# A change to a kernel

A Trainium2 kernel in Tile. Each change is traced through the code before it is run; then its result is given, and at the end why.

## The inputs

From the reference program:

~~~python
D_MODEL = 2048
BATCH = 1
SEQ = 1024
DEPTH = 1
DEC_BATCH = 8
DEC_SEQ = 8
PAST_LEN = 8192
PAGE_SIZE = 128
D_A = D_MODEL // 2
HEAD_A = 64
N_HEADS_A = D_A // HEAD_A
LORA_W = 64
LORA_A = 64
D_B = D_MODEL // 4
POOL_WINDOWS = (2, 4, 8, 16)
N_POOL = len(POOL_WINDOWS)
POOL_GC = D_B // N_POOL
POOL_BUF = max(POOL_WINDOWS) - 1
D_C = D_MODEL - D_A - D_B
N_GROUPS_C = 4
GC = D_C // N_GROUPS_C
CHUNK = 128
SHIFT_W = 3 * D_A + LORA_W + LORA_A
SPLIT_SIZES = (SHIFT_W, D_A, D_B, D_B, D_C, D_C, D_C)
SPLIT_IDX = tuple(int(i) for i in np.cumsum(SPLIT_SIZES)[:-1])
D_IN = sum(SPLIT_SIZES)
EPS = 1e-6
GN_EPS = HEAD_A * 1e-5
LN_EPS = 1e-5
kernel_name = "hybrid_rwkv7_pool_chunkgate_decode_step"
F32 = jnp.float32
_first_inputs = setup_inputs
_narrow_inputs = setup_inputs
~~~

The reference program's inputs, by name, type and shape:

~~~text
x_prompt: float32 [1, 1024, 2048]
x_sample: float32 [8, 8, 2048]
state_shift: float32 [1, 8, 3200]
state_wkv: float32 [1, 8, 16, 64, 64]
state_pool: float32 [1, 8, 15, 512]
norm_g: float32 [1, 2048]
final_norm_g: float32 [2048]
w_in: float32 [1, 2048, 6784]
shift_mu: float32 [1, 3200]
w0: float32 [1, 1024]
w_up: float32 [1, 64, 1024]
a0: float32 [1, 1024]
a_up: float32 [1, 64, 1024]
k_k: float32 [1, 1024]
k_a: float32 [1, 1024]
r_k: float32 [1, 16, 64]
lnx_g: float32 [1, 1024]
lnx_b: float32 [1, 1024]
pool_w: float32 [1, 4, 128, 128]
pool_scale: float32 [1, 512]
gmlp_ln_g: float32 [1, 512]
gmlp_ws: float32 [1, 4, 128, 128]
gmlp_b: float32 [1, 4, 128]
w_out: float32 [1, 2048, 2048]
~~~

## The kernel

This version passes the check below. Parts that the changes do not touch are left out, as marked.

~~~python
import math
from contextlib import ExitStack
import concourse.bass as bass
import concourse.tile as tile
from concourse import mybir
from concourse.masks import make_identity
from concourse._compat import with_exitstack
F32 = mybir.dt.float32
F32R = mybir.dt.float32r
BF16 = mybir.dt.bfloat16
AF = mybir.ActivationFunctionType
ALU = mybir.AluOpType
AX = mybir.AxisListType
PSUM = bass.MemoryType.PSUM
DRAM = bass.MemoryType.DRAM
P = 128
DM = 2048
NK = DM // P
SEQ = 1024
BLK = 512
UN = 256
ND = 64
NB = 8
TD = 8
DIN = 6784
SHW = 3200
CT_SH = SHW // P
HC = 0.5 * math.exp(-0.5)
EPS = 1e-6
GN_EPS = 64 * 1e-5
# ... lines 31 to 37 stand in the diff
    ap = ap.unsqueeze(axis)
    shape = list(ap.shape)
    shape[axis] = n
    return ap.broadcast_to(shape)
@with_exitstack
def tile_trunk(
    ctx: ExitStack,
    tc: tile.TileContext,
    x_prompt, x_sample, state_shift, state_wkv, state_pool, norm_g, final_norm_g, w_in,
    shift_mu, w0, w_up, a0, a_up, k_k, k_a, r_k, lnx_g, lnx_b, pool_w, pool_scale,
    gmlp_ln_g, gmlp_ws, gmlp_b, w_out,
    y_prompt, y_sample, p_shift, p_wkv, p_pool, s_shift, s_wkv, s_pool, s_chunk_v,
):
    nc = tc.nc
    sync, act_e, dve, pool_e, pe = nc.sync, nc.scalar, nc.vector, nc.gpsimd, nc.tensor
    const = ctx.enter_context(tc.tile_pool(name="const", bufs=1))
    actp = ctx.enter_context(tc.tile_pool(name="actp", bufs=1))
    wp = ctx.enter_context(tc.tile_pool(name="wp", bufs=3))
# ... lines 56 to 59 left out
    drb = ctx.enter_context(tc.tile_pool(name="drb", bufs=2, space=DRAM))
    catd = [drp.tile([NK, P, T], F32, name=f"cat{b}") for b, T in ((0, BLK + ND), (1, BLK))]
    xd = [drp.tile([5, 2, XS], F32, name=f"xd{i}") for i in range(2)]
# ... lines 63 to 67 left out
    maskD = ctile([P, 3, 64], "maskD")
# ... lines 69 to 80 left out
    stT = ctile([P, CT_SH, NB], "stT")
    sS = ctile([P, NB, CT_SH], "sS")
    poolT = ctile([P, 4, 120], "poolT")
    ucar = ctile([P, 4, 15], "ucar")
    sUp = ctile([P, 4, NB, 15], "sUp")
# ... lines 86 to 93 left out
    def norm_scale(pool, x, n):
# ... lines 95 to 100 left out
        pool_e.tensor_scalar(ss[:n], ss[:n], 1.0 / DM, EPS, op0=ALU.mult, op1=ALU.add)
        pool_e.tensor_tensor(ss[:n], ss[:n], neghalf[:n, 0:1], op=ALU.pow)
        return ss
    def norm_apply(x, n, ss, gb):
        dve.scalar_tensor_tensor(x[:n], x[:n], ss[:n], gb[:n], op0=ALU.mult, op1=ALU.mult)
# ... lines 106 to 119 left out
    wcount = [0]
    def wload(src):
        raw = wp.tile([P, BLK + ND], F32, tag="raw", name="raw", bufs=4)
        sync.dma_start(raw[:, :512].rearrange("p (k c) -> p k c", c=src.shape[2]), src)
        return raw
    def whigh(raw, keep=None):
        whi = keep[0] if keep else wp.tile([P, 512], F32R, tag="whi", name="whi", bufs=5)
        act_e.copy(whi, raw[:, :512])
        return whi
    def wlow(raw, whi, eng=None, keep=None):
        wlo = keep[1] if keep else wp.tile([P, 512], F32R, tag="wlo", name="wlo", bufs=5)
        wcount[0] += 1
        eng = eng or (pool_e if wcount[0] % 4 else dve)
        eng.tensor_sub(wlo, raw[:, :512], whi.bitcast(F32))
        return wlo
    def wsplit(src, keep=None):
        raw = wload(src)
        whi = whigh(raw, keep)
        return whi, wlow(raw, whi, None, keep)
    def w_src(i):
        ct, kh = ORDER[i // 4], i % 4
        return w_in[0, kh * 512:(kh + 1) * 512, ct * P:(ct + 1) * P].rearrange("(k p) c -> p k c", p=P)
    class Feed:
        def __init__(self):
            self.raws, self.his, self.parts, self.i = {}, {}, {}, 0
# ... lines 145 to 150 left out
                self.his[i] = whigh(self.raws[i])
        def low(self, i, eng=None):
            self.high(i)
            if i in self.raws and i not in self.parts:
                self.parts[i] = self.his[i], wlow(self.raws[i], self.his[i], eng)
        def piece(self):
            i = self.i
            for j in range(i, i + LS):
                self.low(j)
            self.i += 1
            return self.parts[i]
        def ahead(self, step):
            if step == 0:
                self.high(self.i - 1 + LS)
            elif step == 2:
# ... lines 166 to 172 stand in the diff
        xl = lo[k // 4][:, kk, t0:t1]
        wh = whi[:, kk * P:(kk + 1) * P]
# ... lines 175 to 181 stand in the diff
    def dense(b, ct, hi, lo, feed, part=None):
        assert ORDER[feed.i // 4] == ct
        spans = ((0, UN), (UN, BLK + ND)) if b == 0 else ((0, BLK),)
        ps = [part or psd_tile()] + [psd_tile() for _ in spans[1:]]
        todo = list(zip(spans, ps))[1 if part else 0:]
        steps = 0
        for kh in range(4):
# ... lines 189 to 199 stand in the diff
        return [ps[0][:, :UN], ps[0][:, UN:]]
    MU, W0, A0, KK, KA, RK, LG, LB, PS, GG = 0, 25, 33, 41, 49, 57, 65, 73, 81, 85
    HW0, HA0, HKA, OMHKA, HKK, NKK, HLG, HLB = range(8)
    hi, lo = h1 = act_tiles(0)
    with tc.tile_pool(name="prep", bufs=2) as pp, tc.tile_pool(name="setup", bufs=1) as sp, tc.manual_schedule():
        gb = pp.tile([P, DM], F32, name="gb", bufs=1)
        x5, n5, ss5 = [], [P] * 4 + [ND], []
        for tt, n in enumerate(n5):
            x = pp.tile([P, DM], F32, tag="x", name="x", bufs=5)
# ... lines 209 to 213 left out
            x5.append(x)
# ... lines 215 to 236 left out
        def scale(tt):
            ss5.append(norm_scale(pp, x5[tt], n5[tt]))
        def apply(tt, eng):
            x, n, ss = x5[tt], n5[tt], ss5[tt]
            w = DM if eng is dve else 1024
            dve.scalar_tensor_tensor(x[:n, :w], x[:n, :w], ss[:n], gb[:n, :w], op0=ALU.mult, op1=ALU.mult)
            if w < DM:
                pool_e.tensor_scalar(x[:n, w:], x[:n, w:], ss[:n], None, op0=ALU.mult)
                pool_e.tensor_tensor(x[:n, w:], x[:n, w:], gb[:n, w:], op=ALU.mult)
        def spread(tt, js=range(4)):
            t = slice(tt * P, tt * P + n5[tt])
            for j in js:
                pool, tag = ((pss, "s"), (psd, "d"))[(4 * tt + j) % 2]
                split_rows(x5[tt], n5[tt], pool, tag, j, hi[j][:, :, t], lo[j][:, :, t])
# ... lines 251 to 270 left out
        for k in range(0, 4):
            dense_k(part, hi, lo, k, feed.parts[0], 0, UN)
        for k in range(4, 8):
            dense_k(part, hi, lo, k, feed.parts[1], 0, UN)
        spread(4)
        for k in range(8, 12):
            dense_k(part, hi, lo, k, feed.parts[2], 0, UN)
        for k in range(12, 16):
            dense_k(part, hi, lo, k, feed.parts[3], 0, UN)
        both_halves(f_bm8, [8], bm8, "b")
        both_halves(f_maskA, [64], maskA, "a")
        for s in range(3):
            pool_e.tensor_tensor(
                maskD[:, s, :].rearrange("p (b t) -> p b t", b=8),
                maskP[:, s, :].rearrange("p (b t) -> p b t", b=8),
                bc(bm8, 2, 8), op=ALU.mult)
# ... lines 287 to 298 left out
        pool_e.iota(rcnt, pattern=[[0, 4], [1, 16]], base=1, channel_multiplier=0, allow_small_or_imprecise_dtypes=True)
# ... lines 300 to 339 left out
        for g in range(4):
            dve.tensor_tensor(
                wsD[:, g, :].rearrange("p (b t) -> p b t", b=8),
                bc(pt5[0:64, g * 8:(g + 1) * 8], 1, 8), bc(bm8[0:64], 2, 8), op=ALU.mult)
        def ts(out, in_, s1, s2, o0=ALU.mult, o1=ALU.add):
# ... lines 345 to 350 left out
        ts(der[:, HKK], pcol[:, KK:KK + 8], 0.5, 0.0)
        ts(der[:, NKK], pcol[:, KK:KK + 8], -1.0, 0.0)
# ... lines 353 to 357 left out
    def loader(src, T, hi, lo, pool=None):
        def load(k):
            if pool is None:
                raw = wp.tile([P, BLK + ND], F32, tag="raw", name="raw", bufs=4)
# ... lines 362 to 364 left out
            h_, l_ = hi[k // 4][:, k % 4, :T], lo[k // 4][:, k % 4, :T]
# ... lines 366 to 368 left out
    def gate(ps, n, sl):
        act_e.activation(sl[:, :n], ps[:, :n], AF.Tanh, scale=0.5)
        dve.scalar_tensor_tensor(sl[:, :n], sl[:, :n], 1.0, ps[:, :n], op0=ALU.add, op1=ALU.mult)
    def shift_evac(wk, b, ct, ps, xs, u):
# ... lines 373 to 375 left out
        st(xs[:, 1:UN], ps[u][:, 0:UN - 1], mu, xs[:, 1:UN], o1=ALU.add)
        before = ps[0][:, UN - 1:UN] if u else carry[:, ct:ct + 1]
        st(xs[:, 0:1], before, mu, xs[:, 0:1], o1=ALU.add)
        if n > UN:
            xd_ = xs[:, UN:].rearrange("p (b t) -> p b t", b=NB)
            pd = ps[1][:, UN:].rearrange("p (b t) -> p b t", b=NB)
            st(xd_[:, :, 1:8], pd[:, :, 0:7], mu, xd_[:, :, 1:8], o1=ALU.add)
            st(xd_[:, :, 0], stT[:, ct, :], mu, xd_[:, :, 0], o1=ALU.add)
# ... lines 384 to 386 left out
    def st(out, in0, s, in1, o0=ALU.mult, o1=ALU.mult, eng=None):
        (eng or dve).scalar_tensor_tensor(out, in0, s, in1, op0=o0, op1=o1)
    xcount = [0]
    def rwkv_unit(wk, b, p, u, lora, lw, got, pair_ops):
        dec = b == 0 and u == 1
        rs = [slice(0, 64), slice(64, P)]
        hs = [(0, rs[0], rs[1]), (1, rs[1], rs[0])]
        nch = 5 if dec else 4
        n = nch * 64
        col = lambda base: pcol[:, base + p:base + p + 1]
        dcol = lambda i: der[:, i, p:p + 1]
        c3 = lambda ap: ap[:, :n].rearrange("p (c t) -> p c t", t=64)
        (Q2, XB), lw = pair_ops[u], lw[u]
        xr, xk = got["xr", u], got["xk", u]
# ... lines 401 to 404 left out
        def pair(ap):
            return ap[:, :UN].rearrange("p (c t) -> p c t", t=64)
        def decv(ap):
            return ap[:, UN:UN + ND].rearrange("p (b t) -> p b t", t=8)
        def flat(ap):
            return ap.rearrange("p c t -> p (c t)")
        def ps_s(name):
            return pss.tile([P, 512], F32, tag="s", name=name)
        sq, sqh = tmp("sq"), tmpr("sqh")
        act_e.activation(sq[:, :n], xk[:, :n], AF.Square, scale=col(KK))
        act_e.activation(sqh[:, :n], xk[:, :n], AF.Square, scale=col(KK))
        zw, za = ps_s("zw"), ps_s("za")
        pe.matmul(zw[:, :n], lhsT=lora[0][:, 0, :], rhs=lw[0][:, :n], start=True, stop=False)
        pe.matmul(za[:, :n], lhsT=lora[0][:, 1, :], rhs=lw[1][:, :n], start=True, stop=False)
        pe.matmul(zw[:, :n], lhsT=lora[1][0:64, 0, :], rhs=lw[0][0:64, :n], start=False, stop=True)
        pe.matmul(za[:, :n], lhsT=lora[1][64:128, 1, :], rhs=lw[1][64:128, :n], start=False, stop=True)
        D = wk.tile([P, 4 * 65 + 72], F32, tag="D", name="D")
        Dp = D[:, :260].rearrange("p (c t) -> p c t", t=65)
        Dd = D[:, 260:].rearrange("p (b t) -> p b t", t=9)
# ... lines 424 to 451 stand in the diff
        pool_e.tensor_copy(DC, Dp[:, :, 64])
        if dec:
            DCd = wk.tile([P, NB], F32, tag="DCd", name="DCd", bufs=2)
            pool_e.tensor_copy(DCd, Dd[:, :, 8])
        def recip(c):
# ... lines 457 to 492 stand in the diff
                for h, r, _ in hs:
                    pe.matmul(gps[h][:, c % 4 * P:(c % 4 + 1) * P], lhsT=BE[r, c, h:h + 2, :].rearrange("p a s -> p (a s)"),
                              rhs=KG[r, c, h].rearrange("p a s -> p (a s)"), start=True, stop=True)
        def gview(gps, h, cv):
            w = cv.stop - cv.start
            return gps[h][:, :w * P].rearrange("p (w a t) -> p w a t", w=w, a=2)
        def gmask_n(gps, cv, m):
            for h, r, e in hs:
                dve.tensor_tensor(N[r, cv], gview(gps, h, cv)[r, :, h], bc(m[r, 0], 1, cv.stop - cv.start), op=ALU.mult)
        def gmask_q(gps, cv, m, h):
            r = rs[h]
            dve.tensor_tensor(Q2[r, cv, h, 1 - h], gview(gps, h, cv)[r, :, 1 - h], bc(m[r, 1], 1, cv.stop - cv.start), op=ALU.mult)
        def gmask_k(gps, cv, m, h):
# ... lines 506 to 545 stand in the diff
                m = nch - 2 if not odd else 2
# ... lines 547 to 582 stand in the diff
            tv = Tu[:U, :r * e].rearrange("p (a e) -> p a e", e=e)
            pool_e.tensor_tensor(tv, bc(Xu[:U, 0:r, r], 2, e), bc(Nu[:U, r, r + 1:16], 1, r), op=ALU.mult)
            pool_e.tensor_tensor(Xu[:U, 0:r, r + 1:16], Xu[:U, 0:r, r + 1:16], tv, op=ALU.add)
            if dec and r == 7:
                zp = ps_s("zp")
                for bb in range(NB):
                    pe.transpose(zp[:, bb * 64:(bb + 1) * 64], sti[:, bb].rearrange("p h j -> p (h j)"), ident[:64, :64])
                Zd = wk.tile([P, NB, 64], F32, tag="Zd", name="Zd", bufs=2)
            if dec and r == 9:
                act_e.copy(Zd.rearrange("p b i -> p (b i)"), zp)
            if dec and r == 13:
                t1 = ps_s("t1")
                for bb in range(NB):
# ... lines 596 to 617 stand in the diff
        dve.transpose(flat(XT), flat(X))
        def mm32(lhs, rhs, nm, o0=0, m=64, k0=0, k=64):
            q = ps_s(nm)
            qv = q[:, :nch * 32].rearrange("p (c t) -> p c t", t=32)
            for c in range(nch):
                for h in range(2):
                    r = slice(64 * h + k0, 64 * h + k0 + k)
                    pe.matmul(qv[64 * h + o0:64 * h + o0 + m, c], lhsT=lhs(r, c), rhs=rhs(r, c), start=True, stop=True)
            return qv
        def evens(t, r=slice(None), c=slice(None)):
# ... lines 628 to 654 stand in the diff
        for h, r, _ in hs:
# ... lines 656 to 662 stand in the diff
            cw = [cp[:, i * P:(i + 1) * P].rearrange("p (h i) -> p h i", h=2) for i in range(2)]
            cu = [cp[:, 256 + i * 64:320 + i * 64] for i in range(2)]
            for i, q in enumerate(cs):
                for h in range(2):
                    pe.matmul(cw[i][:, h], lhsT=KG[:, q, h].rearrange("p a t -> p (a t)"), rhs=SV[:, q, h, :], start=True, stop=True)
            Ws = []
            for i, q in enumerate(cs):
                W = wk.tile([P, 64], F32, tag="W", name="W", bufs=3)
                dve.tensor_copy(W[rs[0]], cw[i][rs[0], 0])
                act_e.copy(W[rs[1]], cw[i][rs[1], 1])
                Ws.append(W)
# ... lines 674 to 686 stand in the diff
                for h in range(2):
                    pe.matmul(cz[i][:, h], lhsT=Q2[:, q, h].rearrange("p a t -> p (a t)"), rhs=SV[:, q, h, :], start=True, stop=True)
            if c < 3:
                for h, r, _ in hs:
                    st(SV[r, c + 1, h, :], cz[0][r, h], DC[r, c:c + 1], ZD[r], o1=ALU.add)
                ZD = wk.tile([P, 64], F32, tag="ZD", name="ZD", bufs=2)
                for h, r, _ in hs:
                    act_e.activation(ZD[r], SV[r, c + 1, h, :], AF.Copy, scale=DC[r, c + 1:c + 2])
# ... lines 695 to 701 stand in the diff
        sm = wk.tile([P, 8], F32, tag="sm", name="sm")
        sv = wk.tile([P, 8], F32, tag="sv", name="sv")
        ysq = wk.tile([P, UN + ND], F32, tag="ysq", name="ysq")
        dve.reduce_sum(sm[:, :nch], c3(yc), axis=AX.X)
# ... lines 706 to 717 stand in the diff
        if dec:
# ... lines 719 to 729 stand in the diff
            pe.transpose(zo[:64, :P], Zc[:, p, :], ident)
            zs = wk.tile([64, 2, 64], F32, tag="T1", name="zs")
            act_e.copy(zs.rearrange("p h j -> p (h j)"), zo[:64, :P])
        if dec:
# ... lines 734 to 745 stand in the diff
            for h in range(2):
                sync.dma_start(s_wkv[0, :, 2 * p + h].rearrange("b i j -> i b j"), so[:, :, h, :])
        fp = ps_s("fp")
        for w in range(2):
# ... lines 750 to 756 stand in the diff
                m = nch - 2 if not odd else 2
# ... lines 758 to 770 stand in the diff
        n = UN + ND if dec else UN
        win = 2 << g
        U = wk.tile([P, NU_], F32, tag="xk", name="U", bufs=2)
        pool_e.tensor_copy(U[:, 0:15], ucar[:, g, :])
        act_e.copy(U[:, 15:15 + UN], ps[:, :UN])
        pool_e.tensor_copy(ucar[:, g, :], U[:, UN:UN + 15])
        Ud = U[:, 15 + UN:].rearrange("p (b r) -> p b r", r=23)
        if dec:
            pool_e.tensor_copy(Ud[:, :, 0:15], poolT[:, g, :].rearrange("p (b r) -> p b r", r=15))
            act_e.copy(Ud[:, :, 15:23], ps[:, UN:UN + ND].rearrange("p (b t) -> p b t", t=8))
            pool_e.tensor_copy(sUp[:, g], Ud[:, :, 8:23])
        m = NU_ if dec else 15 + UN
        cur, off, sh = U, 0, 1
        while sh < win:
            nxt = wk.tile([P, NU_], F32, tag="xr", name="sB", bufs=3)
# ... lines 786 to 789 left out
        lo = 0
        if b == 0 and u == 0:
            lo = min(win, 16)
            dve.tensor_tensor(cur[:, 15:15 + lo], cur[:, 15:15 + lo], rcnt[:, g, :lo], op=ALU.mult)
            dve.tensor_tensor(U[:, 15:15 + lo], cur[:, 15:15 + lo], U[:, 15:15 + lo], op=ALU.subtract)
        st(U[:, 15 + lo:15 + UN], cur[:, 15 + lo:15 + UN], 1.0 / win, U[:, 15 + lo:15 + UN], o1=ALU.subtract)
        if dec:
            cd = cur[:, 15 + UN:].rearrange("p (b r) -> p b r", r=23)
            st(Ud[:, :, 15:23], cd[:, :, 15:23], 1.0 / win, Ud[:, :, 15:23], o1=ALU.subtract)
        return [U[:, 15:15 + UN]] + ([Ud[:, :, 15:23]] if dec else []), n
    def in_block(wk, b, hi, lo, feed, part):
# ... lines 801 to 815 stand in the diff
            lraw = wk.tile([P, 2, P], F32, tag="ysq", name="lraw")
            for i, src in enumerate((w_up, a_up)):
                for r in (slice(0, 64), slice(64, P)):
                    sync.dma_start(lraw[r, i, :], src[0, :, p * P:(p + 1) * P])
            yield 6
            lora = [wk.tile([P, 2, P], F32R, tag=f"lora{i}", name=f"lora{i}") for i in range(2)]
            act_e.copy(lora[0], lraw)
            dve.tensor_sub(lora[1], lraw, lora[0].bitcast(F32))
            out += lora
            yield
        def evac(tag, ct, ps, got):
            for u in range(2):
                got[tag, u] = wk.tile([P, UN + ND], F32, tag=tag, name=tag, bufs=3 if tag == "xr" else 2)
                shift_evac(wk, b, ct, ps, got[tag, u], u)
                yield 1
        def evac_gate(ps, got):
            for u in range(2):
                got["sl", u] = wk.tile([P, UN + ND], F32, tag="sl", name="sl", bufs=4)
                gate(ps[u], width(u), got["sl", u])
                yield 1
        loras = [[] for _ in range(9)]
        lw, pair_ops = [], []
        def start(ps):
            for u in range(2):
                n = width(u)
                t = wk.tile([P, UN + ND], F32, tag="xr", name="xr", bufs=3)
                shift_evac(wk, b, 24, ps, t, u)
                yield 1
                act_e.activation(t[0:64, :n], t[0:64, :n], AF.Tanh)
                lt = [wk.tile([P, UN + ND], F32R, name=f"lw{i}{u}") for i in range(2)]
# ... lines 846 to 848 left out
                lw.append(lt)
                yield 1
            for u in range(2):
                nch = width(u) // 64
                Q2 = wk.tile([P, nch, 2, 2, 64], F32, name=f"Q2{u}")
                XB = wk.tile([P, nch, 2, 64], F32, name=f"XB{u}")
                pair_ops.append((Q2, XB))
                for h in range(2):
                    e = slice(64 - 64 * h, P - 64 * h)
                    pool_e.memset(Q2[e, :, h, 1 - h, :], 0.0)
                    pool_e.memset(XB[e, :, h, :], 0.0)
            yield
        ps = dense(b, 24, hi, lo, feed, part)
        later(start(ps), 0 if b == 0 else 8)
        later(lora_load(0, loras[0]), 12)
        tick()
        for p in range(8):
            got = {}
            for base, tag in ((0, "xr"), (8, "xk"), (16, "xv")):
                ps = dense(b, base + p, hi, lo, feed)
                ev = evac(tag, base + p, ps, got)
# ... lines 870 to 876 stand in the diff
            ps = dense(b, 25 + p, hi, lo, feed)
            ev = evac_gate(ps, got)
            later(ev, next(ev))
            tick()
        mixc = {}
        def poolw_load():
            mixc["w"] = wk.tile([P, 4, P], F32, tag="BE", name="poolw")
            sync.dma_start(mixc["w"], pool_w[0].rearrange("g c d -> c g d"))
            yield
        later(poolw_load(), 24)
        def pool_mix(g, u, pl, n, sl):
            mp = pss.tile([P, 512], F32, tag="s", name="mp")
            for v, o in zip(pl, (slice(0, UN), slice(UN, UN + ND))):
                pe.matmul(mp[:, o], lhsT=mixc["w"][:, g, :], rhs=v, start=True, stop=True)
            st(sl[:, :n], mp[:, :n], hps[:, g:g + 1], sl[:, :n])
# ... lines 892 to 894 left out
        def pool_group(g):
            ps = dense(b, 33 + g, hi, lo, feed)
            tick()
            pls = [pool_half(wk, b, g, u, ps[u]) for u in range(2)]
            ps = dense(b, 37 + g, hi, lo, feed)
            for u, (pl, n) in enumerate(pls):
                sl = wk.tile([P, UN + ND], F32, tag="xv", name="sl", bufs=2)
                gate(ps[u], n, sl)
                later(pool_mix(g, u, pl, n, sl), 16)
# ... lines 904 to 906 left out
        vn = [wk.tile([P, 2, 512], F32, tag=f"KG{u}", name=f"vn{u}") for u in range(2)]
# ... lines 908 to 919 left out
        for g in range(4):
            ps = dense(b, 45 + g, hi, lo, feed)
            vfs = []
            for u in range(2):
                vf = wk.tile([P, UN + ND], F32, tag="xk" if g % 2 else "xr", name="vf", bufs=2 if g % 2 else 3)
                act_e.copy(vf[:, :width(u)], ps[u][:, :width(u)])
                vfs.append(vf)
            later(v_rows(g, vfs), 16)
            tick()
        def v_norm():
            cst = wk.tile([P, 2, 512], F32, tag="sti", name="mixc")
# ... lines 931 to 934 left out
            if b == 0:
                vts.append((vd, 64))
# ... lines 937 to 945 left out
            for i, (v, n) in enumerate(vts):
                dve.tensor_scalar(v, v, mv[:n, i, 0:1], mv[:n, i, 1:2], op0=ALU.subtract, op1=ALU.mult)
            if b == 0:
                vo = wk.tile([64, 512], F32, tag="Zd", name="vo", bufs=2)
                pool_e.tensor_tensor(vo, vd, cst[:64, 1, :], op=ALU.mult)
                sync.dma_start(s_chunk_v[0].rearrange("b t c -> (b t) c"), vo)
            yield
        later(v_norm(), 16)
        pool_group(2)
        pool_group(3)
        def mix(g):
            ms = []
            for u in range(2):
# ... lines 959 to 965 left out
                st(m[:, :UN].rearrange("p (q t) -> p q t", q=2), mp[:, :UN].rearrange("p (q t) -> p q t", q=2), gg,
                   bc(mixc["b"][:, g, :], 1, 2), o1=ALU.add)
                if width(u) > UN:
                    st(m[:, UN:].rearrange("p (b t) -> p b t", t=8), mp[:, 256:320].rearrange("p (b t) -> p b t", t=8), gg,
                       bc(mixc["b"][:, g, 0:8], 1, 8), o1=ALU.add)
                ms.append(m)
            return ms
        for g in range(4):
            ms = mix(g)
            ps = dense(b, 41 + g, hi, lo, feed)
            for u, m in enumerate(ms):
                n = width(u)
                dve.tensor_tensor(m[:, :n], ps[u][:, :n], m[:, :n], op=ALU.mult)
            tick()
            ps = dense(b, 49 + g, hi, lo, feed)
            for u, m in enumerate(ms):
# ... lines 982 to 984 left out
                st(m[:, :n], m[:, :n], 0.5, sl[:, :n])
                cat_store(b, 12 + g, u, m[:, :n], n)
            tick()
        assert not pending
        if b == 0:
# ... lines 990 to 998 left out
            o = wk.tile([120, 512], F32, tag="sti", name="spo_s")
            act_e.copy(o, t[:120, :])
            sync.dma_start(s_pool[0].rearrange("b r c -> (b r) c"), o)
        else:
# ... lines 1003 to 1010 left out
            o = wk.tile([15, 512], F32, tag="sti", name="ppo_s")
            act_e.copy(o, t[:15, :])
            sync.dma_start(p_pool[0, 0], o)
    def out_block(b):
# ... lines 1015 to 1017 left out
        with tc.tile_pool(name=f"out{b}", bufs=1) as op:
            rows = []
            for tt in range(ntt):
                t0 = b * BLK + tt * P
                if tt < 4:
                    rows.append((x_prompt[0, t0:t0 + P], y_prompt[0, t0:t0 + P], slice(0, P)))
                else:
                    rows.append((xs_flat, ys_flat, slice(0, ND)))
# ... lines 1026 to 1034 left out
            if b == 0:
                dk = op.tile([P, NK, 2, ND], F32R, name="dk")
                def load(k):
                    raw = wp.tile([P, BLK + ND], F32, tag="raw", name="raw", bufs=4)
# ... lines 1039 to 1046 left out
            def side(g, k):
# ... lines 1048 to 1055 left out
                if b == 0 and g in (1, 2) and k % 8 == 0:
# ... lines 1057 to 1060 left out
                    side.x.append(x)
# ... lines 1062 to 1064 left out
            def next_rows(j):
                for i, s in enumerate("hl"):
                    nxt[i].append(act_tile(1, j, s))
# ... lines 1068 to 1074 left out
            def products(q, tt, k, whi, wlo):
                if tt == 4:
                    dd = dk[:, k].rearrange("p s t -> p (s t)")
                    pe.matmul(q, lhsT=dd, rhs=whi, start=(k == 0), stop=False)
                    pe.matmul(q, lhsT=dd, rhs=wlo, start=False, stop=(k == NK - 1))
                    return
                t0 = tt * P
                ah, al = chi[k // 4][:, k % 4, t0:t0 + P], clo[k // 4][:, k % 4, t0:t0 + P]
                pe.matmul(q, lhsT=ah, rhs=whi, start=(k == 0), stop=False)
                pe.matmul(q, lhsT=ah, rhs=wlo, start=False, stop=False)
                pe.matmul(q, lhsT=al, rhs=whi, start=False, stop=(k == NK - 1))
# ... lines 1086 to 1092 left out
            def group(g, tts):
                ps = out_tiles(tts)
                for k in range(NK):
# ... lines 1096 to 1106 left out
            def close(g, tts, ps, gain=True):
# ... lines 1108 to 1116 left out
                for tt in tts:
# ... lines 1118 to 1121 left out
                    if gain and (b == 1 or g == 3):
                        dve.tensor_tensor(rv, rv, fg[0][rr, gs], op=ALU.mult)
            def finish(tts, gain=False):
                for tt in tts:
                    _, dst, rr = rows[tt]
                    rs = op.tile([P, 1], F32, tag="rs", name="rs", bufs=2)
                    dve.reduce_sum(rs[rr], ss[rr, tt, :], axis=AX.X)
                    dve.tensor_scalar(rs[rr], rs[rr], 1.0 / DM, EPS, op0=ALU.mult, op1=ALU.add)
                    pool_e.tensor_tensor(rs[rr], rs[rr], neghalf[rr, 0:1], op=ALU.pow)
                    if gain:
                        for q in (2, 0, 3, 1):
                            cs = slice(q * 512, (q + 1) * 512)
                            rv = res[tt][rr, cs]
                            if q == 3:
                                st(rv, rv, rs[rr], fg[0][rr, cs])
                            elif q == 2:
                                dve.tensor_scalar(rv, rv, rs[rr], None, op0=ALU.mult)
                            else:
                                act_e.activation(rv, rv, AF.Copy, scale=rs[rr])
                            sync.dma_start(dst[:, cs], rv)
                        continue
                    for q in range(2):
                        cs = slice(q * 1024, (q + 1) * 1024)
                        if q:
                            act_e.activation(res[tt][rr, cs], res[tt][rr, cs], AF.Copy, scale=rs[rr])
                        else:
                            dve.tensor_scalar(res[tt][rr, cs], res[tt][rr, cs], rs[rr], None, op0=ALU.mult)
                        sync.dma_start(dst[:, cs], res[tt][rr, cs])
            def last_group():
                lags, lag = (0, 2, 5, 10), 10
                ps, kept = out_tiles(range(ntt)), []
                for k in range(NK + lag):
                    if k < NK:
                        kw = [op.tile([P, 512], F32R, tag=f"kw{i}", name="kw", bufs=lag + 2) for i in range(2)]
                        kept.append(wsplit(w_out_src(3, k), kw))
                    for tt in range(ntt):
                        if 0 <= k - lags[tt] < NK:
                            products(ps[tt], tt, k - lags[tt], *kept[k - lags[tt]])
                        if k - lags[tt] == NK - 1:
# ... lines 1161 to 1164 left out
            if b == 0:
                for g in range(3):
                    for tt in range(ntt):
                        rv = res[tt][rows[tt][2], g * 512:(g + 1) * 512]
                        dve.tensor_tensor(rv, rv, fg[0][rows[tt][2], g * 512:(g + 1) * 512], op=ALU.mult)
# ... lines 1170 to 1180 left out
    hi, lo = h1
    for b in range(2):
        with tc.tile_pool(name=f"work{b}", bufs=1) as wk:
            with tc.manual_schedule():
                in_block(wk, b, hi, lo, feed, part)
        (hi, lo), feed = out_block(b)
        part = None
_INS = ["x_prompt", "x_sample", "state_shift", "state_wkv", "state_pool", "norm_g", "final_norm_g", "w_in",
# ... lines 1189 to 1192 left out
def kernel(**inputs):
# ... lines 1194 to 1198 left out
    for name in _INS:
        a = np.ascontiguousarray(inputs[name])
        arrays[f"in_{name}_dram"] = a
        args.append(nc.dram_tensor(f"in_{name}_dram", a.shape, mybir.dt.from_np(a.dtype), kind="ExternalInput").ap())
    for i, shape in enumerate(_OUTS):
        args.append(nc.dram_tensor(f"out_{i}_dram", shape, F32, kind="ExternalOutput").ap())
# ... lines 1205 to 1208 left out
~~~

## The check

Each version is built for the chip and then run in the instruction-level simulator with its race detector on. The run must end, and the outputs must be finite and agree with the reference within bounds. A version can fail by a data race, a semaphore race, a deadlock, NaN or inf, wrong values, a read of memory that it has not written, or a refusal by the build. The simulator fills memory that was never written with NaN and refuses most reads of bytes that still belong to an earlier tile. Tile gives a tile its slot at its first write; tiles of one tag take their slots in the order in which the code first writes them, while other ready work may be reordered; a deadlock over slots is found when the kernel is built.

## Change 1, to the kernel above

~~~diff
--- before.py
+++ after.py
@@ -31,7 +31,8 @@
 LN_EPS = 1e-5
 XS = 4160
 LS, NPD, LD = 3, 3, 3
-GAP, CH, DT, DX, DP = 32, (2, 2, 1), 5, 4, 3
+GAP = 64
+Y = [[[2, 2, 2, 2, 2, 2, 2, 2, 2, 2, 2, 2, 2, 2, 2, 2, 2, 2, 2, 2, 2, 2, 2, 2, 2, 2, 2, 8, 6, 8, 4, 2, 4, 2, 2, 2, 2, 4, 2, 4, 4, 4, 3, 2, 2, 2, 6, 2, 4, 2, 2, 2, 4, 2] for _ in range(2)] for _ in range(2)]
 ORDER = [24] + [x + p for p in range(8) for x in (0, 8, 16, 25)] + [33, 37, 34, 38, 45, 46, 47, 48, 35, 39, 36, 40] \
     + [x + g for g in range(4) for x in (41, 49)]
 def bc(ap, axis, n):
@@ -166,7 +167,7 @@
                 self.low(self.i - 1 + LS)
                 self.load(self.i - 1 + LS + LD)
     hook = [None]
-    def dense_k(q, hi, lo, k, piece, t0, t1):
+    def dense_k(q, hi, lo, k, piece, t0, t1, pause=False):
         whi, wlo = piece
         kk = k % 4
         xh = hi[k // 4][:, kk, t0:t1]
@@ -175,7 +176,11 @@
         wl = wlo[:, kk * P:(kk + 1) * P]
         o = q[:, :t1 - t0]
         pe.matmul(o, lhsT=wh, rhs=xh, start=(k == 0), stop=False)
+        if pause and k % 2:
+            hook[0]()
         pe.matmul(o, lhsT=wh, rhs=xl, start=False, stop=False)
+        if pause and k % 2 == 0:
+            hook[0]()
         pe.matmul(o, lhsT=wl, rhs=xh, start=False, stop=(k == NK - 1))
     def psd_tile():
         return psd.tile([P, 512], F32, tag="d", name="dps")
@@ -189,11 +194,11 @@
             piece = feed.piece()
             for (t0, t1), q in todo:
                 for k in range(4 * kh, 4 * kh + 4):
-                    dense_k(q, hi, lo, k, piece, t0, t1)
+                    dense_k(q, hi, lo, k, piece, t0, t1, b == 1)
                     steps += 1
+                    if steps < NK * len(todo):
+                        hook[0]()
                     if steps % len(todo) == 0:
-                        if steps < NK * len(todo):
-                            hook[0]()
                         feed.ahead(steps // len(todo) % 4)
         if b == 0:
             return [ps[0][:, :UN], ps[1][:, :UN + ND]]
@@ -424,28 +429,28 @@
         pool_e.memset(Dp[:, :, 0], 1.0)
         if dec:
             pool_e.memset(Dd[:, :, 0], 1.0)
-        yield 1
+        yield Y[b][u][0]
         uu, tha = tmp("uu"), tmp("tha")
         act_e.activation(uu[:, :n], zw[:, :n], AF.Tanh, scale=0.5, bias=dcol(HW0))
         act_e.activation(tha[:, :n], za[:, :n], AF.Tanh, scale=0.5, bias=dcol(HA0))
         sql = tmpr("sql")
         dve.tensor_sub(sql[:, :n], sq[:, :n], sqh[:, :n].bitcast(F32))
-        yield 1
+        yield Y[b][u][1]
         act_e.activation(uu[:, :n], uu[:, :n], AF.Copy, bias=1.0)
-        yield 1
+        yield Y[b][u][2]
         S = tmp("S")
         dve.tensor_tensor_scan(S[:, :n], smask[:, :n], uu[:, :n], 0.0, op0=ALU.mult, op1=ALU.add)
         n2p = ps_s("n2p")
         pe.matmul(n2p[:, :n], lhsT=bones, rhs=sqh[:, :n], start=True, stop=False)
         pe.matmul(n2p[:, :n], lhsT=bones, rhs=sql[:, :n], start=False, stop=True)
-        yield 1
+        yield Y[b][u][3]
         Di = tmp("Di")
         act_e.activation(Di[:, :n], S[:, :n], AF.Exp, scale=HC)
         act_e.activation(Dp[:, :, 1:65], pair(S), AF.Exp, scale=-HC)
         if dec:
             act_e.activation(Dd[:, :, 1:9], decv(S), AF.Exp, scale=-HC)
         dve.tensor_scalar(sq[:, :n], n2p[:, :n], 2.0, 1e-12, op0=ALU.mult, op1=ALU.max)
-        yield 1
+        yield Y[b][u][4]
         kp = tmp("kp")
         act_e.activation(kp[:, :n], tha[:, :n], AF.Identity, scale=dcol(HKA), bias=dcol(OMHKA))
         DC = wk.tile([P, 4], F32, tag="DC", name="DC", bufs=3)
@@ -457,36 +462,35 @@
             cs = slice(c * 64, c * 64 + 64)
             dve.reciprocal(sq[:, cs], sq[:, cs])
         BE = wk.tile([P, nch, 3, 64], F32, tag="BE", name="BE")
-        yield 1
+        yield Y[b][u][5]
         dve.tensor_mul(kp[:, :n], kp[:, :n], xk[:, :n])
         recip(0)
-        yield 1
+        yield Y[b][u][6]
         dve.tensor_mul(BE[:, :, 1, :], c3(kp), c3(Di))
         recip(1)
-        yield 1
+        yield Y[b][u][7]
         st(Di[:, :n], tha[:, :n], 1.0, Di[:, :n], o0=ALU.add)
         recip(2)
-        yield 1
+        yield Y[b][u][8]
         st(kp[:, :n], xr[:, :n], col(RK), kp[:, :n])
         recip(3)
-        yield 1
+        yield Y[b][u][9]
         if dec:
             recip(4)
         dve.tensor_mul(Di[:, :n], Di[:, :n], sq[:, :n])
-        for h, r, _ in hs:
-            yield 1
-            st(BE[r, :, 2 * h, :], c3(xk)[r], dcol(HKK)[r], c3(Di)[r])
-        yield 1
+        yield Y[b][u][10]
         KG = wk.tile([P, nch, 2, 2, 64], F32, tag=f"KG{u}", name="KG")
         for h, r, _ in hs:
-            st(KG[r, 0:4, h, h, :], pair(xk)[r], dcol(NKK)[r], Dp[r, :, 0:64])
             pool_e.tensor_tensor(KG[r, 0:4, h, 1 - h, :], pair(xr)[r], Dp[r, :, 1:65], op=ALU.mult)
             if dec:
-                kd, rd = (KG[r, 4, h, x, :].rearrange("p (b t) -> p b t", t=8) for x in (h, 1 - h))
-                st(kd, decv(xk)[r], dcol(NKK)[r], Dd[r, :, 0:8])
-                pool_e.tensor_tensor(rd, decv(xr)[r], Dd[r, :, 1:9], op=ALU.mult)
-            yield 1
-        yield 1
+                pool_e.tensor_tensor(KG[r, 4, h, 1 - h, :].rearrange("p (b t) -> p b t", t=8), decv(xr)[r], Dd[r, :, 1:9], op=ALU.mult)
+            st(BE[r, :, 2 * h, :], c3(xk)[r], dcol(HKK)[r], c3(Di)[r])
+            yield Y[b][u][11]
+        for h, r, _ in hs:
+            st(KG[r, 0:4, h, h, :], pair(xk)[r], dcol(NKK)[r], Dp[r, :, 0:64])
+            if dec:
+                st(KG[r, 4, h, h, :].rearrange("p (b t) -> p b t", t=8), decv(xk)[r], dcol(NKK)[r], Dd[r, :, 0:8])
+            yield Y[b][u][12]
         N = wk.tile([P, nch, 64], F32, tag=f"N{u}", name="N")
         def gmm(gps, cs):
             for c in cs:
@@ -506,40 +510,53 @@
             e = rs[1 - h]
             dve.tensor_tensor(KG[e, cv, h].rearrange("p c a t -> p c (a t)"), gview(gps, h, cv)[e].rearrange("p w a t -> p w (a t)"),
                               bc(m[e, h:h + 2].rearrange("p a t -> p (a t)"), 1, cv.stop - cv.start), op=ALU.mult)
+        ndr = drb.tile([5, 2, XS], F32, tag="ndr", name="ndr")
+        U = nch * 8
+        if dec:
+            sti = wk.tile([64, NB, 2, 64], F32, tag="sti", name="sti")
+            for h in range(2):
+                sync.dma_start(sti[:, :, h, :], state_wkv[0, :, 2 * p + h].rearrange("b i j -> i b j"))
         cP, cD = slice(0, 4), slice(4, 5)
+        if dec:
+            gps = [ps_s("gp") for _ in range(2)]
+            gmm(gps, (4,))
+            yield Y[b][u][13]
+            gmask_n(gps, cD, maskD)
+            for h in range(2):
+                gmask_k(gps, cD, maskD, h)
+                gmask_q(gps, cD, maskD, h)
+            yield Y[b][u][14]
         gps = [ps_s("gp") for _ in range(2)]
         gmm(gps, range(2))
         kph, kpl = tmpr("kph"), tmpr("kpl")
         act_e.copy(kph[:, :n], kp[:, :n])
-        yield 1
+        yield Y[b][u][15]
         gmm(gps, range(2, 4))
         pool_e.tensor_sub(kpl[:, :n], kp[:, :n], kph[:, :n].bitcast(F32))
-        yield 1
+        yield Y[b][u][16]
         gmask_n(gps, cP, maskP)
-        yield 1
+        yield Y[b][u][17]
+        for h in range(2):
+            sync.dma_start(ndr[:nch, h, :4096].rearrange("c (s t) -> s c t", t=64), N[rs[h]])
         for h in range(2):
             gmask_k(gps, cP, maskP, h)
             gmask_q(gps, cP, maskP, h)
-            yield 1
+            yield Y[b][u][18]
         xv = got["xv", u]
         vp = ps_s("vp")
-        if dec:
-            gpd = [ps_s("gp"), vp[:, 384:]]
-            gmm(gpd, (4,))
         for w in range(2):
             pe.transpose(vp[:, w * P:(w + 1) * P], xv[:, w * P:(w + 1) * P], ident)
         if dec:
             pe.transpose(vp[0:64, 256:384], xv[:, UN:UN + ND], ident)
-            yield 1
-            gmask_n(gpd, cD, maskD)
-        ndr = drb.tile([5, 2, XS], F32, tag="ndr", name="ndr")
-        U = nch * 8
-        yield 1
-        for h in range(2):
-            sync.dma_start(ndr[:nch, h, :4096].rearrange("c (s t) -> s c t", t=64), N[rs[h]])
+        yield Y[b][u][19]
         def units(d):
             v = d[:nch].rearrange("c h x -> (c h x)").rearrange("(u q) -> u q", q=1040)
             return v[:, :1024].rearrange("u (s t) -> u s t", t=64)[:, :, :16]
+        Nu = wk.tile([40, 16, 16], F32, tag="Nu", name="Nu")
+        Xu = wk.tile([40, 16, 16], F32, tag="Xu", name="Xu")
+        Tu = wk.tile([40, 64], F32, tag="Tu", name="Tu")
+        sync.dma_start(Nu[:U], units(ndr))
+        sync.dma_start(Xu[:U], units(ndr))
         SV = wk.tile([P, nch, 2, 64], F32, tag=f"SV{u}", name="SV")
         for odd in range(2):
             for h in range(2):
@@ -547,36 +564,23 @@
                 (act_e.copy if odd == h else dve.tensor_copy)(
                     SV[rs[1 - h], odd:nch:2, h, :],
                     vp[64 * odd:64 * odd + 64, :m * P].rearrange("p (w k i) -> p w k i", k=2, i=64)[:, :, h, :])
-        yield 1
+        yield Y[b][u][20]
         bps = [ps_s("bp") for _ in range(2)]
         for c in range(nch):
             for h, r, _ in hs:
                 pe.transpose(bps[h][:, c * 64:(c + 1) * 64], BE[r, c, h:h + 2, :].rearrange("p a s -> p (a s)"), ident[r, r])
-        yield 1
+        yield Y[b][u][21]
         for h in range(2):
-            if dec:
-                gmask_k(gpd, cD, maskD, h)
-                gmask_q(gpd, cD, maskD, h)
             act_e.copy(Q2[:, :nch, h, h, :], c3(bps[h]))
             if not h:
-                yield 1
+                yield Y[b][u][22]
         bo = ps_s("bo")
         pe.matmul(bo[:, :n], lhsT=bones, rhs=kph[:, :n], start=True, stop=False)
         pe.matmul(bo[:, :n], lhsT=bones, rhs=kpl[:, :n], start=False, stop=True)
-        yield 1
-        Nu = wk.tile([40, 16, 16], F32, tag="Nu", name="Nu")
-        Xu = wk.tile([40, 16, 16], F32, tag="Xu", name="Xu")
-        Tu = wk.tile([40, 64], F32, tag="Tu", name="Tu")
-        sync.dma_start(Nu[:U], units(ndr))
-        sync.dma_start(Xu[:U], units(ndr))
+        yield Y[b][u][23]
         bv = wk.tile([P, UN + ND], F32, tag="bv", name="bv", bufs=3)
         dve.tensor_mul(bv[:, :n], bo[:, :n], xv[:, :n])
-        yield 1
-        if dec:
-            sti = wk.tile([64, NB, 2, 64], F32, tag="sti", name="sti")
-            for h in range(2):
-                sync.dma_start(sti[:, :, h, :], state_wkv[0, :, 2 * p + h].rearrange("b i j -> i b j"))
-        yield 1
+        yield Y[b][u][24]
         pool_e.memset(Xu[:U].rearrange("u s t -> u (s t)")[:, ::17], 1.0)
         for r in range(1, 15):
             e = 15 - r
@@ -596,22 +600,22 @@
                     for h, r_, _ in hs:
                         pe.matmul(t1[r_, bb * 16:(bb + 1) * 16], lhsT=Zd[r_, bb, :], rhs=KG[r_, 4, h, :, bb * 8:(bb + 1) * 8], start=True, stop=True)
             if r % 2 == 0:
-                yield 1
-        yield 1
+                yield Y[b][u][25]
+        yield Y[b][u][26]
         if dec:
             for h, r, _ in hs:
                 dve.tensor_copy(KG[r, 4, h].rearrange("p a (b t) -> p a b t", t=8),
                                 t1[r, :128].rearrange("p (b a t) -> p a b t", a=2, t=8))
                 pool_e.tensor_copy(SV[r, 4, h, :], ident[r, r])
-        yield DT - 1
+        yield Y[b][u][27]
         xdr = xd[xcount[0] % 2]
         xcount[0] += 1
         sync.dma_start(units(xdr), Xu[:U])
-        yield 3
+        yield Y[b][u][28]
         X = wk.tile([P, nch, 64], F32, tag="X", name="X")
         for h in range(2):
             sync.dma_start(X[rs[h]], xdr[:nch, h, :4096].rearrange("c (s t) -> s c t", t=64))
-        yield DX
+        yield Y[b][u][29]
         XT = wk.tile([P, nch, 64], F32, tag="XT", name="XT")
         Q16 = wk.tile([P, nch, 32], F32, tag="Q16", name="Q16")
         Q32 = wk.tile([P, nch, 32], F32, tag="Q32", name="Q32")
@@ -628,27 +632,27 @@
             return t.rearrange("p c (q z e) -> p c q z e", z=2, e=16)[r, c][..., 0, :]
         def qe(ap):
             return ap.rearrange("p c (q e) -> p c q e", e=16)
-        yield 2
+        yield Y[b][u][30]
         q = mm32(lambda r, c: N[r, c, :], lambda r, c: evens(XT, r, c), "qa")
-        yield 1
+        yield Y[b][u][31]
         mA = maskA.rearrange("p (q z e) -> p q z e", z=2, e=16)[:, :, 0, :]
         dve.tensor_tensor(qe(Q16), qe(q), bc(mA, 1, nch), op=ALU.mult)
-        yield 2
+        yield Y[b][u][32]
         d2 = mm32(lambda r, c: X[r, c, :], lambda r, c: Q16[r, c, :], "d2")
-        yield 1
+        yield Y[b][u][33]
         dve.tensor_tensor(evens(XT), qe(d2), evens(XT), op=ALU.add)
-        yield 1
+        yield Y[b][u][34]
         dve.transpose(flat(X), flat(XT))
-        yield 1
+        yield Y[b][u][35]
         q = mm32(lambda r, c: N[r, c, 32:64], lambda r, c: XT[r, c, 0:32], "qb", 32, 32, 0, 32)
-        yield 1
+        yield Y[b][u][36]
         for r in (slice(32, 64), slice(96, 128)):
             act_e.copy(Q32[r], q[r])
         for h, eng in enumerate((act_e.copy, pool_e.tensor_copy)):
             eng(XB[rs[h], :nch, h, :], X[rs[h]])
-        yield 2
+        yield Y[b][u][37]
         d3 = mm32(lambda r, c: Q32[r, c, :], lambda r, c: X[r, c, 32:64], "d3", 0, 32, 32, 32)
-        yield 1
+        yield Y[b][u][38]
         dve.tensor_copy(XB[0:32, :nch, 0, 32:64], d3[0:32])
         act_e.copy(XB[64:96, :nch, 1, 32:64], d3[64:96])
         yc = wk.tile([P, UN + ND], F32, tag="yc", name="yc")
@@ -656,7 +660,7 @@
             act_e.copy(SV[r, 0, h, :], Zc[r, p, :])
         ZD = wk.tile([P, 64], F32, tag="ZD", name="ZD", bufs=2)
         act_e.activation(ZD, Zc[:, p, :], AF.Copy, scale=DC[:, 0:1])
-        yield 2
+        yield Y[b][u][39]
         for c in range(4):
             cs = [0, 4] if dec and c == 0 else [c]
             cp = psc.tile([P, 512], F32, tag="c", name="cp")
@@ -674,13 +678,13 @@
             for i, q in enumerate(cs):
                 for h, _, e in hs:
                     act_e.copy(yc[e, q * 64:(q + 1) * 64], cw[i][e, h])
-            yield CH[0]
+            yield Y[b][u][40]
             for i, q in enumerate(cs):
                 pe.matmul(cu[i], lhsT=XB[:, q].rearrange("p a t -> p (a t)"), rhs=Ws[i], start=True, stop=True)
             for i, q in enumerate(cs):
                 dve.tensor_copy(SV[rs[0], q, 0, :], cu[i][rs[0]])
                 act_e.copy(SV[rs[1], q, 1, :], cu[i][rs[1]])
-            yield CH[1]
+            yield Y[b][u][41]
             cq = ps_s("cq")
             cz = [cq[:, i * P:(i + 1) * P].rearrange("p (h i) -> p h i", h=2) for i in range(2)]
             for i, q in enumerate(cs):
@@ -695,7 +699,7 @@
             else:
                 for h, r, _ in hs:
                     st(Zc[r, p, :], cz[0][r, h], DC[r, 3:4], ZD[r], o1=ALU.add)
-            yield CH[2]
+            yield Y[b][u][42]
             for i, q in enumerate(cs):
                 for h, _, e in hs:
                     dve.tensor_tensor(yc[e, q * 64:(q + 1) * 64], yc[e, q * 64:(q + 1) * 64], cz[i][e, h], op=ALU.add)
@@ -706,12 +710,12 @@
         dve.tensor_scalar(sm[:, :nch], sm[:, :nch], 1.0 / 64, None, op0=ALU.mult)
         dve.tensor_tensor(c3(yc), c3(yc), bc(sm[:, :nch], 2, 64), op=ALU.subtract)
         act_e.activation(ysq[:, :n], yc[:, :n], AF.Square)
-        yield 1
+        yield Y[b][u][43]
         if dec:
             svx = wk.tile([P, 2, NB, 64], F32, tag="sti", name="svx")
             for h in range(2):
                 pool_e.tensor_tensor(svx[:, h], bc(SV[:, 4, h, :], 1, NB), bc(bm8, 2, 64), op=ALU.mult)
-        yield 1
+        yield Y[b][u][44]
         dve.reduce_sum(sv[:, :nch], c3(ysq), axis=AX.X)
         dve.tensor_scalar(sv[:, :nch], sv[:, :nch], 1.0 / 64, GN_EPS, op0=ALU.mult, op1=ALU.add)
         pool_e.tensor_tensor(sv[:, :nch], sv[:, :nch], neghalf[:, :nch], op=ALU.pow)
@@ -719,11 +723,11 @@
             zq = ps_s("zq")
             for h in range(2):
                 pe.matmul(zq[rs[h], :], lhsT=Q2[:, 4, h, h, :], rhs=svx[:, h].rearrange("p b i -> p (b i)"), start=True, stop=True)
-        yield 1
+        yield Y[b][u][45]
         if dec:
             dve.tensor_tensor(Zd.rearrange("p b i -> p (b i)"), zq, Zd.rearrange("p b i -> p (b i)"), op=ALU.add)
             pool_e.tensor_tensor(Zd, Zd, bc(DCd, 2, 64), op=ALU.mult)
-        yield DP
+        yield Y[b][u][46]
         dve.tensor_tensor(c3(yc), c3(yc), bc(sv[:, :nch], 2, 64), op=ALU.mult)
         if b == 1 and u == 1:
             zo = ps_s("zo1")
@@ -734,12 +738,12 @@
             so = wk.tile([64, NB, 2, 64], F32, tag="sti", name="so")
             for b0 in (0, 4):
                 if b0:
-                    yield 1
+                    yield Y[b][u][47]
                 zo = ps_s("zo")
                 for bb in range(4):
                     pe.transpose(zo[:64, bb * P:(bb + 1) * P], Zd[:, b0 + bb, :], ident)
                 act_e.copy(so[:, b0:b0 + 4].rearrange("p b h j -> p (b h j)"), zo[:64, :])
-        yield 2
+        yield Y[b][u][48]
         if b == 1 and u == 1:
             sync.dma_start(p_wkv[0, 0, 2 * p:2 * p + 2].rearrange("h i j -> i h j"), zs)
         if dec:
@@ -750,7 +754,7 @@
             pe.transpose(fp[:, w * P:(w + 1) * P], yc[:, w * P:(w + 1) * P], ident)
         if dec:
             pe.transpose(fp[0:64, 256:384], yc[:, UN:UN + ND], ident)
-        yield 1
+        yield Y[b][u][49]
         yf = wk.tile([P, UN + ND], F32, tag="ysq", name="yf")
         for odd in range(2):
             for h in range(2):
@@ -758,13 +762,13 @@
                 act_e.activation(c3(yf)[rs[h], odd:nch:2],
                                  fp[64 * odd:64 * odd + 64, :m * P].rearrange("p (w k t) -> p w k t", k=2, t=64)[:, :, 1 - h, :],
                                  AF.Identity, scale=dcol(HLG)[rs[h]], bias=dcol(HLB)[rs[h]])
-        yield 1
+        yield Y[b][u][50]
         dve.tensor_tensor(bv[:, :n], yf[:, :n], bv[:, :n], op=ALU.add)
-        yield 1
+        yield Y[b][u][51]
         pool_e.tensor_tensor(bv[:, :n], bv[:, :n], got["sl", u][:, :n], op=ALU.mult)
-        yield 2
+        yield Y[b][u][52]
         cat_store(b, p, u, bv[:, :n], n)
-        yield 1
+        yield Y[b][u][53]
     NU_ = 15 + UN + NB * 23
     def pool_half(wk, b, g, u, ps):
         dec = b == 0 and u == 1
@@ -801,15 +805,15 @@
         width = lambda u: UN + ND if b == 0 and u == 1 else UN
         pending = []
         slot, seq = [0], [0]
-        def later(gen, d):
+        def later(gen, d, f=2):
             seq[0] += 1
-            pending.append((slot[0] + d, seq[0], gen))
+            pending.append((slot[0] + f * d, seq[0], gen, f))
         def tick():
             for item in sorted(x for x in pending if x[0] <= slot[0]):
                 pending.remove(item)
                 d = next(item[2], None)
                 if d:
-                    pending.append((item[0] + d, item[1], item[2]))
+                    pending.append((item[0] + item[3] * d, item[1], item[2], item[3]))
             slot[0] += 1
         hook[0] = tick
         def lora_load(p, out):
@@ -870,7 +874,7 @@
                 later(ev, next(ev))
                 if tag == "xk":
                     for u in range(2):
-                        later(rwkv_unit(wk, b, p, u, loras[p], lw, got, pair_ops), 2 + GAP * u)
+                        later(rwkv_unit(wk, b, p, u, loras[p], lw, got, pair_ops), 4 + GAP * u, 1)
                     if p < 7:
                         later(lora_load(p + 1, loras[p + 1]), 37)
                 tick()
~~~

### Trace

1. The hunks, in order.
   - Constants: `GAP` goes from 32 to 64, and table `Y[b][u][i]` replaces `CH`, `DT`, `DX` and `DP`.
   - `dense_k`: gains `pause`, which calls `hook[0]()` between the matmuls of one `psd` group.
   - `dense`: the hook now runs per step, with `pause` when `b == 1`.
   - `rwkv_unit`, first half: yields read `Y`; `BE`, `KG` and `Dp`/`Dd` work is reordered.
   - Decode: the chunk-4 Gram matrices, their masks and the `sti` load move up; `gpd` inside `vp` goes away. Tags "s" (PSUM) and "sti" (SBUF).
   - `ndr`, `Nu`, `Xu`, `Tu`: the DMAs move up.
   - Chain and tail: only the yields change.
   - `later`/`tick`: a factor `f` scales the delays. The unit starts at `4 + GAP * u` with `f = 1`.

2. Does `Y` have every index? The code uses 0 to 53. The row is 27 twos (0 to 26), then 8 (27), 6, 8, 4, 2, 4, 2, 2, 2, 2, 4 (37), 2, 4 (39), 4 (40), 4 (41), 3 (42), 2, 2, 2, 6 (46), 2, 4 (48), 2, 2, 2, 4 (52), 2 (53). That is 54 entries, so no index error arises.

3. How many slots does one `p` take?
   - With `b == 0`, `todo` has two spans, so `steps` reaches 32. `if steps < NK * len(todo): hook[0]()` fires 31 times, and the `tick()` after the dense makes 32.
   - With `b == 1` there are 16 pause hooks, 15 step hooks and one tick, again 32.
   - Four denses per `p` give 128 slots. Units of the same `u` are 128 apart; u=0 and u=1 are 64 apart. The old figures were 64 and 32, so both are scaled by two.

4. Does a hook inside an accumulation group harm it? The hooked work writes tiles of other tags, hence other banks. `first_mm` clears only the bank it writes, by the Trainium skill's PSUM page. The group in `q` keeps its bits, so this closes.

5. Is every reordered operand written before it is read? For each `h`, `KG[r, 0:4, h, 1 - h]` and `KG[r, 0:4, h, h]` are written before `gmm`, and so are chunk 4's two halves. `BE[r, :, 2 * h]` follows the final `Di` multiply. `N[r, 4]` comes from `gmask_n(gps, cD, maskD)` and `N[r, 0:4]` from `gmask_n(gps, cP, maskP)`, both ahead of the DMA from `N[rs[h]]`. `gmask_k` overwrites only rows `e` of `KG`, after the matmuls read rows `r`. The last `units` row reads 3120 + 960 + 16 = 4096, inside the 4096 written. The values close.

6. Ages within a decode unit (b=0, u=1), counted from its first segment.
   - Yields 0 to 10 give 22, where `KG` begins. Yields 11 and 12, twice each, give 30. At 30 the `sti` DMAs are issued.
   - 13 and 14: 34. 15 to 17: 40. 18 twice: 44. 19 to 24: 56.
   - In the `r` loop a yield follows each even `r`. After r=2, 4, 6 the age is 62, so r=7, with the `zp` transposes reading `sti`, runs at 62. The loop ends at 70 and yield 26 gives 72.
   - 27: 80. 28: 86. 29: 94. 30 to 39 add 28: 122, chain c=0. Each c adds 4 + 4 + 3 = 11, so the chain ends at 166.
   - 43: 168, where `svx` is written. 44: 170, where `zq` reads `svx`. 45: 172. 46: 178, where `so` is first written. 47: 180. 48: 184, the store from `so`.

7. Does tag "sti" still suffice? `sti`, `svx` and `so` all carry `tag="sti"` with no `bufs`, in `work{b}`, opened with `bufs=1`: one slot. Unit p+1 loads its `sti` at 128 + 30 = 158 on unit p's clock. Unit p writes `svx` only at 168 and `so` at 178. The first writes thus go in code order `sti(p)`, `sti(p+1)`, `svx(p)`, `so(p)`.

8. Was that so before? Under the old counts the decode unit loaded `sti` at 28, wrote `svx` at 83, and stored `so` at 91. The next load came at 64 + 28 = 92, after everything. Moving the load ahead of the Gram matrices breaks this: the doubled old place would be 56 + 128 = 184, whereas it now stands at 158.

9. Can the new order still make progress?
   - `sti(p+1)` takes the slot: `sti(p)` was last read at 62. The load has no other obstacle.
   - `svx(p)` needs that slot, so it waits until the last reader of `sti(p+1)` is done. Those readers are the `zp` transposes of unit p+1, at 128 + 62 = 190.
   - `zq(p)` is `ps_s("zq")`, tag "s", first written by matmuls with `rhs=svx[:, h]`, at 170. `zp(p+1)` is also `ps_s`, tag "s", first written at 190, so after `zq(p)` in tag order.
   - Hence `zp(p+1)` waits behind `zq(p)`, `zq(p)` needs `svx(p)`, `svx(p)` needs the slot of `sti(p+1)`, and that slot is freed by `zp(p+1)`. The cycle is closed. The number of "s" buffers, whose line is left out, does not matter, since order within the tag is enough.

10. Could reordering of ready work open it? The only edges used are data edges, the single slot, and first-write order within a tag. Taking `sti(p+1)` later than `svx(p)` would reverse the code order of one tag, so reordering gives no way out.

11. Are other single-slot tags strained? `KG1` is first written at 128 + 22 = 150 while the older decode unit reads `KG[:, q, h]` for c=3 at 155. The old counts put both at 77, and `sorted` ran the older unit first. `yc` is first written by the following u=0 unit at 64 + 118 = 182, while the decode unit transposes it at 184. These overlaps are smaller, and reordering might absorb them. What `tc.manual_schedule()` allows is not printed, so they stay possible only.

12. Weighing: the "sti" cycle first arises in block 0 between p=0's and p=1's decode units and depends on no timing. It ranks above the `KG1` and `yc` overlaps. No wrong operand or unwritten read was found ahead of it. The expected result is a slot deadlock, reported when the kernel is built.

Verdict before the run: it deadlocks (chance of passing: 4 in 100).

### Result

The version deadlocked.

~~~text
DeadlockException: Deadlock detected!
Tile svx_2806 (needed by I-2807, InstTensorTensor from kernel.py::717) is waiting for a slot of tag 'sti' of pool 'work0' (bufs=1); all of that tag's slots are held by sti_2705.
Tile raw_2906 (needed by I-2907, InstDMACopy from kernel.py::124) is waiting for a slot of tag 'raw' (without tag= or offset=, a tile's tag is its name) of pool 'wp' (bufs=4); all of that tag's slots are held by raw_2591, raw_2650, raw_2740, raw_2818.
If the tiles on a line above must be live at the same time, raise bufs= for their tag or give some of them another tag.
  line 1209, in kernel: with tile.TileContext(nc) as tc:
~~~

## Trying a fix

Steps 7 to 9 found this: sti_2705 is p=1's early load and holds tag 'sti' (work0, bufs=1), so svx_2806 waits. The waiting raw_2906 belongs to pool 'wp', likely a consequence. The repair moves the load behind the preceding unit's store from `so`.

~~~diff
--- before.py
+++ after.py
@@ -513,8 +513,4 @@
         ndr = drb.tile([5, 2, XS], F32, tag="ndr", name="ndr")
         U = nch * 8
-        if dec:
-            sti = wk.tile([64, NB, 2, 64], F32, tag="sti", name="sti")
-            for h in range(2):
-                sync.dma_start(sti[:, :, h, :], state_wkv[0, :, 2 * p + h].rearrange("b i j -> i b j"))
         cP, cD = slice(0, 4), slice(4, 5)
         if dec:
@@ -582,4 +578,8 @@
         dve.tensor_mul(bv[:, :n], bo[:, :n], xv[:, :n])
         yield Y[b][u][24]
+        if dec:
+            sti = wk.tile([64, NB, 2, 64], F32, tag="sti", name="sti")
+            for h in range(2):
+                sync.dma_start(sti[:, :, h, :], state_wkv[0, :, 2 * p + h].rearrange("b i j -> i b j"))
         pool_e.memset(Xu[:U].rearrange("u s t -> u (s t)")[:, ::17], 1.0)
         for r in range(1, 15):
~~~

The load now stands at age 56, slot 184 on the earlier unit's clock, the same slot as its store from `so`; `sorted` runs the smaller `seq` first, so the store precedes it. Readers at age 62 still follow. No space is added. The `KG1` and `yc` overlaps remain, and the first deadlock may have hidden one at `yc`; their last readers seem independent of the waiting writes, so a pass is likelier. Chance of passing: 77 in 100.

The patched version passed the check.

The run confirms that the moved load closes the slot deadlock; the patched version was not run on a chip. The patch cures the fault: at slot 184 the store from `so` precedes the next `sti` load, held there by the order of `seq`. It gives up the early load, whose lead over the `zp` transposes falls from 32 slots to 6. A load behind the `yield` after r=2, at age 58, would also follow that store, without resting on `seq`.

## Why change 1 failed

The deciding rule stands under the check: tiles of one tag are first written in the order in which the code writes them; and with one slot each waits until the earlier tile has had its last use, read or write. Before the change, the distance between neighbouring decode units kept `svx` and `so` ahead of the next unit's load, by one slot at the store.

On a chip. The build stops while the instructions are being ordered, so no program exists and nothing reaches a chip.

The trace in hindsight. Steps 6 to 9 decided it. Step 9's link through tag "s", `zq(p)` before `zp(p+1)`, fits the code, but the message names no "s" tile and shows `raw` blocked as well. Step 10 rests on the stated rule that one tag's first writes keep code order, and step 12's p=0 and p=1 pair is not named by the message. Of step 11's doubts, the patched version keeps both the `KG1` overlap (150 against 155) and the `yc` overlap (182 against 184) and passes.

To carry over. When a change moves a load earlier in overlapping software-pipelined units, lay out the first writes of every tile sharing its one-slot tag across two neighbouring units, and check that no tile's last use waits for a tile that takes the slot after it. Placing the next unit's load after the older unit's last use was enough here, but the rule does not demand it: the `KG1` and `yc` overlaps pass.
